# A change to a kernel

A Trainium2 kernel in raw Bass. Each change is traced through the code before it is run; then its result is given, and at the end why.

## The inputs

From the reference program:

~~~python
D_MODEL = 1024
BATCH = 1
SEQ = 256
DEPTH = 2
GRID_W = 64
CTX_LEN = 256
D_MIX = D_MODEL
HEAD_DIM = 64
ATT_W = D_MIX // 2
N_HEADS = ATT_W // HEAD_DIM
N_KV_HEADS = 2
GQA_GROUP = N_HEADS // N_KV_HEADS
KV_W = N_KV_HEADS * HEAD_DIM
CONV_W = D_MIX // 4
FOUR_W = D_MIX - ATT_W - CONV_W
FOUR_HEADS = 4
FOUR_HEAD_DIM = FOUR_W // FOUR_HEADS
CONV_K = 31
WINDOW = 128
BLOCK = 128
ROPE_BASE = 10000.0
EPS = 1e-6
NEG_INF = -1e30
SPLITS = (ATT_W, KV_W, KV_W, ATT_W, CONV_W, CONV_W, CONV_W, FOUR_W, FOUR_W)
IN_W = ATT_W + 2 * KV_W + ATT_W + 3 * CONV_W + 2 * FOUR_W
DEPTH_2 = 1
ROPE_THETA = 10000.0
RMS_EPS = 1e-6
Q_BLOCK = 128
A_HEADS = 8
A_KV_HEADS = 2
IDX_HEADS = 4
IDX_DIM = 64
TOPK_MAX = 256
B_PATTERNS = ((128, 1), (512, 4), (2048, 16))
B_N_GROUPS = 3
B_HEADS = 8
MEM_LEN = 256
M_HEADS = 4
M_HEAD_DIM = 128
BRANCH_WIDTH = 512
N_BRANCHES = 3
MOE_GROUPS = 4
EXPERTS_PER_GROUP = 4
N_EXPERTS = 16
MOE_TOPK = 2
EXPERT_HIDDEN = 512
IN_WIDTH = 6212
def setup_inputs(seed=0):
    out = dict(first_inputs(seed))
    for name, value in second_inputs(seed + 1).items():
        if name != "x":
            out[name + "_2"] = value
    return out
def setup_inputs(seed=0):
    import zlib
    import numpy as np
    out = dict(_drawn_inputs(seed))
    spreads = {}
    factors = {'attn_sink': 8.0,
     'conv_b': 3.333,
     'conv_ln_g': 4.75,
     'conv_ln_b': 3.989,
     'b_four': 4.503,
     'g_mem_2': 8.0,
     'b_gate_2': 2.725,
     'b_group_2': 29.84,
     'b_sub_2': 43.792,
     'g_final_2': 7.774,
     'g_ffn_2': 6.942}
    for name, (base, spread) in spreads.items():
        noise = np.random.default_rng([zlib.crc32(name.encode()), seed]).standard_normal(out[name].shape)
        drawn = base * np.exp(spread * noise) if base else spread * noise
        out[name] = jnp.asarray(drawn.astype(out[name].dtype))
    for name, factor in factors.items():
        out[name] = (out[name] * factor).astype(out[name].dtype)
    return out
~~~

## The kernel

This version passes the check below. Parts that the changes do not touch are left out, as marked.

~~~python
from contextlib import ExitStack
import numpy as np
import concourse.bass as bass
from concourse import mybir
ALU = mybir.AluOpType
ACT = mybir.ActivationFunctionType
AX = mybir.AxisListType
F32 = mybir.dt.float32
P = 128
D = 1024
KT = D // P
SEQ = 256
TT = SEQ // P
DEPTH = 2
HEADS, KVH, HD = 8, 2, 64
# ... lines 16 to 45 left out
SEQUENCE = (("gate", 0, 0, 4), ("ada", 1, 0, 2), ("gate", 1, 0, 4), ("ada", 1, 2, 2), ("gate", 2, 0, 4), ("ada", 2, 0, 2),
            ("gate", 3, 0, 4), ("ada", 2, 2, 2), ("gate", 4, 0, 4), ("gate", 5, 0, 4))
GATES_FROM = ADA_BLOCKS + sum(len(f) for f in FILLS)
FILL_STEPS = ([(what, x, 2 * q) for what, x, a, n in SEQUENCE for q in range(a, a + n)],
# ... lines 50 to 55 left out
    bank = 1 if what == "ada" or x == GATES - 1 else 0
    before = [fill_of(0, *f)[0] for f in FILLS[0][:n - ADA_BLOCKS] if (f[0] == "ada") == bank]
# ... lines 58 to 109 left out
def constants():
# ... lines 111 to 139 left out
    norm = 1.0 / np.sqrt(SEQ * HD)
# ... lines 141 to 154 left out
def build(nc, w_stream, ada_in, x_in, mem_in, cols_in, wfour_in, wsmall_in, c0_in, c1_in, c2_in, slots_in, mv_kept, mem_kept, slots, rows, out):
    ctx = ExitStack()
    with ctx:
# ... lines 158 to 167 left out
        NB = sb("NB", [P, 2048])
        RS, RI, SA = (NB[:, n:n + 512] for n in (0, 512, 1024))
# ... lines 170 to 280 left out
        lin_ready, lin_taken = sem("lin_ready"), sem("lin_taken")
# ... lines 282 to 287 left out
        sq_ready, sq_added = sem("sq_ready"), sem("sq_added")
# ... lines 289 to 292 left out
        NORMS = ["l0", "l1", "fin1", "mix"]
        ffn_in, ffn_scale, tk_ready, tk_in = (sem(n) for n in ("ffn_in", "ffn_scale", "tk_ready", "tk_in"))
        normed = {n: sem(f"normed_{n}") for n in NORMS}
        shifted = {n: sem(f"shifted_{n}") for n in ("l0", "l1")}
# ... lines 297 to 312 left out
        def col(name, i=0, n=1):
            a = COL[name][0] + i
            return cols[:, a:a + n]
        def t0(name):
            return c0[:, slice(*C0[name])]
# ... lines 318 to 324 left out
        def item(q, ks, mask, vs, bank, scale, sink=None, to=None, qs=None):
# ... lines 326 to 363 left out
        STAGES = {"l0": layer_items(0), "l1": layer_items(1), "abm": branch_a() + branch_b() + branch_m()}
        first, scored_first, n, extra = {}, {}, 0, 0
        for name, items in STAGES.items():
# ... lines 367 to 378 left out
        turn = {}
# ... lines 380 to 383 left out
        def _(pe):
            mm, tr = nc.tensor.matmul, nc.tensor.transpose
            at = {"lin": 0, "aux": 0, "block": 0, "sq": 0, "owed": 0, "open": 0}
            def lin_bank(key=None):
                n = at["lin"]
                if n >= 2:
                    pe.wait_ge(lin_taken, n - 1)
                at["lin"] += 1
                if key is not None:
                    turn[key] = n
                return lin[n % 2]
            def aux_bank(key=None):
# ... lines 396 to 399 left out
                if key is not None:
                    turn[key] = n
# ... lines 402 to 420 left out
            def product(dst, rhs, wait_k=None, order=range(KT)):
                w = block_of_weights()
                for n, k in enumerate(order):
                    if wait_k:
                        wait_k(n)
                    m = mm(dst, w[:, k, :], rhs(k), start=n == 0, stop=n == KT - 1)
# ... lines 427 to 430 left out
            def fill(layer, i):
                ns = 2 - layer
                if i < len(FILL_STEPS[layer]):
                    what, x, k0 = FILL_STEPS[layer][i]
                    n, b, taken = fill_of(layer, what, x)
                    bank = sc[:, b, 512:1024]
                    if k0 == 0:
                        pe.wait_ge(fill_taken, taken)
                        if n in (ADA_BLOCKS, ADA_BLOCKS + 2):
                            pe.wait_ge(four_taken, b + 1)
                    if what == "ada":
                        m = ada_step(bank, k0)
                    else:
                        if k0 == 0:
                            filling["w"] = block_of_weights()
                        for k in range(k0, k0 + PER_STEP[layer]):
                            m = mm(bank[:, 0:ns * SEQ], filling["w"][:, k, :], H[:, 0:ns, k, :],
                                   start=k == 0, stop=k == KT - 1)
                            if k < KT - 1:
                                frees(m)
                    if k0 + PER_STEP[layer] == KT:
                        m.then_inc(fill_ready, 1)
                if layer == 0 and i in ADA_TURNS:
# ... lines 454 to 466 stand in the diff
                    mm(bank[:, 0:SEQ], t0("ones_d"), SA[:, x * SEQ:(x + 1) * SEQ], start=True, stop=True).then_inc(lin_ready, 1)
            def memory_keys(layer, sums):
                pe.wait_ge(keys_in, 16 * (layer + 1))
                for x in range(2):
                    w = block_of_weights()
                    for k in range(KT):
                        m = mm(sc[:, x, 0:SEQ], w[:, k, :], H[:, 1, k, :], start=k == 0, stop=k == KT - 1)
                        if k < KT - 1:
                            frees(m)
                        if x == 0 and k == 5:
                            sums()
                    m.then_inc(keys_ready, 1)
            def projected_out(key, rhs, n, wait_k, order=range(KT)):
                for t in range(KT):
                    bank = aux_bank((*key, t))
                    product(bank[:, 0:n], rhs, wait_k if t == 0 else None, order).then_inc(aux_ready, 1)
            def ada_step(bank, k0):
                used_up = at["owed"]
                w = [block_of_weights().rearrange("p k m -> p (k m)") for _ in range(ADA_BLOCKS)]
                for k in range(2):
                    for j in range(ADA_BLOCKS):
                        m = mm(bank[32 * j:32 * j + 32, :], SC[:, k0 + k, :], w[2 * (j // 2) + k][:, j % 2 * 512:j % 2 * 512 + 512],
# ... lines 489 to 492 left out
            def ada_turned(chunk, rows):
                bank = aux_bank(("mod", chunk))
                for c in range(4):
                    m = tr(bank[:, c * P:(c + 1) * P], rows[:, c * P:(c + 1) * P], t0("ident"))
# ... lines 497 to 501 left out
            def token_tiles(key, tiles, after_all=None):
                w = [unit_of_weights() for _ in range(2)]
                for n, (src, tt, width) in enumerate(tiles):
                    bank = lin_bank((*key, n))
                    last = after_all is None and n == len(tiles) - 1
                    for k in range(KT):
                        m = mm(bank[:, 0:width], src[:, k, tt * P:(tt + 1) * P], w[k // 4][:, k % 4, 0:width],
                               start=k == 0, stop=k == KT - 1)
                        if last and k == 3:
# ... lines 511 to 513 left out
                    m.then_inc(lin_ready, 1)
                if after_all:
                    bank, n, rhs = after_all()
                    for k in range(KT):
                        m = mm(bank[:, 0:n], w[k // 4][:, k % 4, 384:512], rhs(k), start=k == 0, stop=k == KT - 1)
                        if k == 3:
                            m.then_inc(unit_free, 1)
                    m.then_inc(lin_ready, 1)
                at["owed"] += 1
            def turn_tile(key, n_done, v, n):
                pe.wait_ge(lin_taken, n_done + 1)
                bank = aux_bank(("turn", key))
                for j in range(n):
                    m = tr(bank[:, j * P:(j + 1) * P], SQ[:, v % 2, j * P:(j + 1) * P], t0("ident"))
                m.then_inc(aux_ready, 1)
            def attention(name, between):
                items, lag = STAGES[name], LAG[name]
                n_pairs = len(items) // 2
                for p in range(n_pairs + lag + 1):
                    if p < n_pairs:
# ... lines 534 to 537 left out
                        for n, k in enumerate(pair[0]["ks"]):
                            b = a + k.shape[-1]
                            for x, it in enumerate(pair):
                                m = mm(sc[:, x, a:b], it["qs"][n], it["ks"][n], start=True, stop=True, skip_group_check=True)
# ... lines 542 to 546 left out
                    if lag <= p < n_pairs + lag:
                        for i in (2 * (p - lag), 2 * (p - lag) + 1):
# ... lines 549 to 552 left out
                            for j in range(nk):
                                if j % 4 == 0:
                                    bank = lin_bank()
                                m = tr(bank[:, j % 4 * P:(j % 4 + 1) * P], buf[:, 1 + j * P:1 + (j + 1) * P], t0("ident"))
                                if j % 4 == 3 or j == nk - 1:
                                    m.then_inc(lin_ready, 1)
                            T_LAST[g] = at["lin"] - 1
                    for q in valued(p, n_pairs, lag):
                        a = 2 * q
                        pair, g = items[a:a + 2], first[name] + a
                        pe.wait_ge(lin_taken, T_LAST[g + 1] + 1)
# ... lines 564 to 567 left out
                        for x, j in turns if pair[0]["bank"][0] != pair[1]["bank"][0] else sorted(turns):
                            m = mm(bank[pair[x]["bank"]], pair[x]["vs"][j], PT[:, (g + x) % TURNED, j * P:(j + 1) * P],
                                   start=j == 0, stop=j == nk - 1)
                        m.then_inc(aux_ready, 1)
            def attended(name):
                pe.wait_ge(aux_taken, V_TURN[first[name] + len(STAGES[name]) - 1] + 1)
            def memory_values(banks, w, tt, ks):
                for k in ks:
                    if tt == 0 and k < 4:
                        pe.wait_ge(mem_scaled, k + 1)
                    m = mm(banks[tt][:, :], MG[:, k, tt * P:(tt + 1) * P], w[:, k % 4, :], start=k == 0, stop=k == KT - 1)
                return m
            def ada_block(b):
# ... lines 581 to 584 left out
                for k in range(KT):
                    c = 32 * (k % 4)
                    m = mm(bank[c:c + 32, :], SC[:, k, :], ADA0[2 * b + k // 4][:, k % 4, :], start=k < 4, stop=k >= 4)
                m.then_inc(fill_ready, 1)
            def ada_folded(b):
                bank = aux_bank(("mod", 0, b))
                pe.wait_ge(fill_taken, b + 1)
                for j in range(4):
                    m = mm(bank[:, 2 * j:2 * j + 2], S1[:, b, 1 + j * P:1 + (j + 1) * P], t0("fold"), start=True, stop=True)
# ... lines 594 to 596 left out
            banks = [lin_bank(("mv", tt)) for tt in range(TT)]
            w = unit_of_weights()
            for tt in range(TT):
                m = memory_values(banks, w, tt, range(4))
            m.then_inc(unit_free, 1)
            pe.wait_ge(c0_in_s, 16)
            pe.wait_ge(sq_added, KT - 1)
            for tt in range(TT):
                mm(sc[:, 0, tt:tt + 1], RS[:, tt * P:(tt + 1) * P], t0("ones_d")[:, 0:1], start=True, stop=True)
            mm(sc[:, 0, 256:512], t0("ones_d"), RS[:, 0:SEQ], start=True, stop=True).then_inc(first_ms, 1)
            w = unit_of_weights()
            memory_values(banks, w, 0, (4, 5))
            pe.wait_ge(sq_added, 2 * (KT - 1))
            at["sq"] = 2
            mm(sc[:, 1, 0:512], t0("ones_d"), SA[:, :], start=True, stop=True).then_inc(first_ms, 1)
            memory_values(banks, w, 0, (6, 7)).then_inc(lin_ready, 1)
            pe.wait_ge(silu_c, 1)
            ada_block(0)
            memory_values(banks, w, 1, (4, 5))
            ada_folded(0)
            memory_values(banks, w, 1, (6, 7)).then_inc(lin_ready, 1)
            at["owed"] += 1
            opened = [lin_bank(("l0", 0)), lin_bank(("l0", 1)), sc[:, 0, 0:512], sc[:, 1, 0:512]]
            w4 = [block_of_weights() for _ in range(4)]
            pe.wait_ge(first_root, 2)
            for b in range(ADA_BLOCKS):
                for t in range(4):
                    for k in (2 * b, 2 * b + 1):
                        shifted_both(k, 0)
                        m = mm(opened[t][:, :], w4[t][:, k, :], H[:, 0:2, k, :], start=k == 0, stop=k == KT - 1)
                    if b == ADA_BLOCKS - 1:
                        m.then_inc(lin_ready if t < 2 else open_ready, 1)
# ... lines 629 to 632 left out
            for layer in range(DEPTH):
                L = f"l{layer}"
                ns = 2 if layer == 0 else 1
                for t in TILES1[4:] if layer == 0 else TILES1:
# ... lines 637 to 639 left out
                    if t == GF + 1:
                        token_tiles((L, "tok"), [(H[:, s], tt, 384 if s < ns else P) for s in range(2) for tt in range(TT)],
                                    lambda: (lin_bank((L, GF + 1)), n, rhs))
                        continue
                    if layer == 0 and t == QQ:
                        pe.wait_ge(consts_in, 3 * 16)
                        for l in range(DEPTH):
                            pe.wait_ge(fill_taken, ADA_BLOCKS - 1 + l)
                            mm(sc[:, l, 512:1024], t1("bc"), wfour[:, l, :, :], start=True, stop=True).then_inc(four_ready, 1)
                            mm(lin_bank(("four", l))[:, :], t1("bs"), wfour[:, l, :, :], start=True, stop=True).then_inc(lin_ready, 1)
                    bank = lin_bank((L, t))
                    product(bank[:, 0:n], rhs,
                            (lambda k: shifted_both(k, 1)) if t == 0 else
                            (lambda k: pe.wait_ge(shifted[L], KT + k + 1)) if layer == 1 and t == KK else None).then_inc(lin_ready, 1)
                n = ns * SEQ
                pe.wait_ge(lin_taken, turn[L, "tok", 3] + 1)
                for s in range(ns):
                    bank = lin_bank((L, "dft", s))
                    for f in range(2):
                        for t in range(TT):
                            m = mm(bank[:, f * 256:(f + 1) * 256], FT[:, s * TT + t, f * P:(f + 1) * P], t1(f"dft{t}"), start=t == 0, stop=t == 1)
                    m.then_inc(lin_ready, 1)
                pe.wait_ge(conv_done, layer + 1)
                bank = aux_bank((L, "mean"))
                for t in range(2):
                    m = mm(bank[:, 0:n], t0("ones_c"), CV[:, t, 0:ns, :], start=t == 0, stop=t == 1)
                m.then_inc(aux_ready, 1)
                pe.wait_ge(lin_taken, turn[L, "dft", ns - 1] + 1)
                for t in range(2):
                    bank, c = aux_bank((L, "four", t)), slice(t * P, (t + 1) * P)
                    even, odd = slice(0, ns * (NYQ + 1)), slice(ns * (NYQ + 1), ns * SEQ)
                    for f in range(2):
                        mm(bank[:, even], WF[:, layer, 0, f, c], CS[:, 0:ns, f, 0:NYQ + 1], start=f == 0, stop=f == 1)
                    for f in range(2):
                        m = mm(bank[:, odd], WF[:, layer, 1, f, c], CS[:, 0:ns, f, NYQ + 1:], start=f == 0, stop=f == 1)
                    m.then_inc(aux_ready, 1)
                pe.wait_ge(conv_sq, layer + 1)
                bank = lin_bank((L, "var"))
                for t in range(2):
                    m = mm(bank[:, 0:n], t0("ones_c"), SQ[:, t, 0:n], start=t == 0, stop=t == 1)
                m.then_inc(lin_ready, 1)
                pe.wait_ge(roped, 5 * (layer + 1))
                pe.wait_ge(open_taken, 2)
                if layer:
                    pe.wait_ge(keys_taken, 2)
# ... lines 685 to 691 stand in the diff
                    if (t - BV) % 4 == 0:
                        token_tiles(("bv", (t - BV) // 4), [(HB[:, tt], 0, 512) for tt in range(TT)])
                    continue
                bank = lin_bank(("in2", t))
                product(bank[:, 0:SEQ], lambda k: H[:, 0, k, :],
                        (lambda k: pe.wait_ge(normed["mix"], k + 1)) if t == 0 else None).then_inc(lin_ready, 1)
                if t == AV + 13:
                    turn_tile(("in2", AV), turn["in2", AV], 0, TT)
                if t == BQ:
                    bank = aux_bank("iw")
                    for tt in range(TT):
                        for k in range(KT):
                            m = mm(bank[:, 4 * tt:4 * tt + 4], H[:, 0, k, tt * P:(tt + 1) * P], wsmall[:, k, 20:24],
                                   start=k == 0, stop=k == KT - 1)
                    m.then_inc(aux_ready, 1)
                if t == BQ + 2:
                    pe.wait_ge(roped, 5 * DEPTH + 8)
                    for tt in range(TT):
                        s, w = IDX_TURN + tt, P * (tt + 1)
                        pe.wait_ge(scores_taken, s - 1)
                        for h in range(4):
                            r = slice(h % 2 * HD, h % 2 * HD + HD)
                            a = h % 2 * 512 + h // 2 * w
                            m = mm(sc[:, s % 2, a:a + w], PR[r, AT[IQ] + h // 2, tt * P:(tt + 1) * P],
# ... lines 716 to 718 left out
            pe.wait_ge(lin_taken, turn["bv", 2, 1] + 1)
            pe.wait_ge(mv_in, 16)
            pe.wait_ge(aux_taken, turn["turn", ("in2", AV)] + 1)
            pe.wait_ge(idx_mask, 1)
            def gate(t, b):
                bank = lin_bank(("gate", t, b))
                product(bank[:, 0:SEQ], lambda k: H[:, 0, k, :]).then_inc(lin_ready, 1)
# ... lines 726 to 731 left out
            for mp in range(4):
                for n in range(max(EARLY, 6 * mp), 6 * mp + 6):
                    gate(*divmod(n, 3))
                if mp == 0:
                    turn["prefetch"] = at["block"] // UNIT + SLOTS
                    attended("abm")
                for b in range(3):
                    w = block_of_weights()
                    for i in range(2):
                        bank = aux_bank(("branch", 2 * mp + i, b))
                        for k in range(4):
                            m = mm(bank[:, 0:SEQ], w[:, 4 * i + k, :], Y[:, 4 * b + k, :], start=k == 0, stop=k == 3)
# ... lines 744 to 746 left out
            def logits_step(k):
                pe.wait_ge(ffn_in, k + 1)
                for tt in range(TT):
                    m = mm(lin[tt][:, 0:20], H[:, 0, k, tt * P:(tt + 1) * P], wsmall[:, k, 0:20], start=k == 0, stop=k == KT - 1)
# ... lines 751 to 753 left out
            def blank(key):
                mm(aux[turn[key] % 2][:, 0:256], t0("ident"), t0("tri"), start=True, stop=True)
            pe.wait_ge(lin_taken, at["lin"])
# ... lines 757 to 764 left out
            pe.wait_ge(aux_taken, turn["out2", KT - 2] + 1)
            blank(("out2", KT - 2))
            logits_step(KT - 1)
            at["sq"] += 1
            pe.wait_ge(sq_added, (KT - 1) * at["sq"])
            for x in range(TT):
                m = mm(sc[:, 1, x:x + 1], SA[:, x * P:(x + 1) * P], t0("ones_d")[:, 0:1], start=True, stop=True)
            m.then_inc(ffn_ms, 1)
            for tt in range(TT):
                if tt:
                    pe.wait_ge(aux_taken, turn["out2", KT - 1] + 1)
                    blank(("out2", KT - 1))
                    pe.wait_ge(ffn_root, 1)
                for k in range(KT):
                    m = tr(sc[:, tt, k * P:(k + 1) * P], H[:, 0, k, tt * P:(tt + 1) * P], t0("ident"))
                m.then_inc(tk_ready, 1)
            pe.wait_ge(aux_taken, turn["out2", KT - 1] + 1)
            blank(("out2", KT - 1))
            def residual(tt):
                for half in range(2):
                    bank = lin_bank()
                    for k in range(4):
                        m = tr(bank[:, k * P:(k + 1) * P], X[:, 0, 4 * half + k, tt * P:(tt + 1) * P], t0("ident"))
                    m.then_inc(lin_ready, 1)
# ... lines 789 to 792 left out
            one, before = t0("tri")[:, P:2 * P], t0("tri")[:, 0:P]
            mm(bank[:, 0:16], before, MK1[:, 0, :], start=True, stop=True)
            mm(bank[:, 16:32], before, MK1[:, 1, :], start=True, stop=False)
            mm(bank[:, 16:32], one, MK1[:, 0, :], start=False, stop=True).then_inc(aux_ready, 1)
            bank = aux_bank("counts")
            for tt in range(TT):
                m = mm(bank[:, 0:16], one, MK1[:, tt, :], start=tt == 0, stop=tt == 1)
            m.then_inc(aux_ready, 1)
            residual(1)
            turn["residual"] = at["lin"]
            pe.wait_ge(aux_taken, turn["places"] + 1)
            blank("places")
            def gather(halves=(0, 1)):
                for half in halves:
                    for k in range(4):
                        for tt in range(TT):
                            a = 4 * half + k
                            m = mm(sc[:, 0, a * P:(a + 1) * P], TK[:, tt, a * P:(a + 1) * P], SEL[:, tt, :],
# ... lines 811 to 816 left out
            pe.wait_ge(lin_taken, at["lin"])
            assert at["owed"] == 0
            def experts(i, late=0, last=False):
                def unit(j):
                    n = PAIR_UNITS * (i if isinstance(i, int) else PAIRS - 1 if last else PAIRS - 2) + j
                    w, landed, rounds = place_of(n)
                    if not last:
# ... lines 824 to 831 left out
                def both(bank, left, n_k, j0, done, between=None):
                    for j in range(n_k // 2):
# ... lines 834 to 836 left out
                        for k in (2 * j, 2 * j + 1):
                            for x in range(2):
                                c = slice(x * CAP, (x + 1) * CAP)
                                m = mm(bank[c, :], left[:, k, c], w(k % 2 * 2 + x), start=k == 0, stop=k == n_k - 1)
# ... lines 841 to 850 left out
                if last:
                    pe.wait_ge(e_sw, 1)
                    for tt in range(TT):
                        m = tr(sc[:, 1, tt * P:(tt + 1) * P], SW[:, tt, :], t0("ident"))
# ... lines 855 to 862 left out
                for k in range(4):
                    m = tr(aux[0][:, k * P:(k + 1) * P], SG[:, k * P:(k + 1) * P], t0("ident"))
                m.then_inc(e_turned, 1)
                if last:
                    for k in range(KT):
                        m = tr(lin[k // 4][:, k % 4 * P:(k % 4 + 1) * P], col("g_last", k).broadcast_to([P, P]), t0("ident"))
# ... lines 869 to 873 left out
                both(aux[0], HT, 4, 10, e_y, scattered_lo if last else None)
            def scattered(half):
                for tt in range(TT):
                    mm(sc[:, tt, half * 512:(half + 1) * 512], SWT[:, tt * P:(tt + 1) * P], YS[:, half * 512:(half + 1) * 512],
# ... lines 878 to 889 left out
            experts(last_pair, turns, last=True)
# ... lines 891 to 893 left out
        def _(sp):
# ... lines 895 to 910 left out
            full = turn["prefetch"] // SLOTS
# ... lines 912 to 915 left out
            for u in range(SLOTS * full, turn["prefetch"]):
                sp.wait_ge(unit_free, u - SLOTS + 1)
                load(u, u % SLOTS)
            sp.wait_ge(aux_ready, V_TURN[first["abm"] + len(STAGES["abm"]) - 1] + 1)
            for n in range(RING_AT - 2):
                sp.dma_start(ASIDE[n], w_stream[BASE + n].rearrange("p b n -> p (b n)")).then_inc(aside_in[n], 16)
            again = turn["prefetch"] // SLOTS + 1
            for u in range(turn["prefetch"], min(head, SLOTS * again)):
# ... lines 924 to 940 left out
            sp.wait_ge(aux_ready, turn["branch", KT - 1, 2] + 1)
# ... lines 942 to 946 left out
            sp.wait_ge(aux_ready, turn["out2", KT - 1] + 1)
# ... lines 948 to 951 left out
            sp.wait_ge(lin_ready, turn["residual"])
# ... lines 953 to 975 left out
        def _(act):
            fn = nc.scalar.activation
            at = {"lin": 0, "sq": 0, "warm": 0}
            def take():
                n = at["lin"]
                at["lin"] += 1
                act.wait_ge(lin_ready, n + 1)
                return lin[n % 2]
# ... lines 984 to 997 left out
            def warm_up(f):
                n = at["warm"]
                at["warm"] += 1
                fn(warm[:, n:n + 1], col("eps"), f)
            def squared_all(src, ns, ready, between={}):
                warm_up(ACT.Sqrt)
                for k in range(KT):
                    ready(k)
                    if k in between:
                        between[k]()
                    if k >= 2:
                        act.wait_ge(sq_added, (KT - 1) * at["sq"] + max(1, k - 2))
                    elif k == 0 and at["sq"]:
                        act.wait_ge(sq_added, (KT - 1) * at["sq"])
                    fn(SQ[:, k % 2, 0:ns * SEQ], src(k), ACT.Square).then_inc(sq_ready, 1)
                at["sq"] += 1
            def squares(name, src, ns, ready, between={}):
# ... lines 1015 to 1021 stand in the diff
                sinks = sum(x["sink"] is not None for n_, its in STAGES.items() for x in its if first[n_] < first[name])
                for p in range(n_pairs + lag + 1):
                    between(2 * p)
                    for x in range(2):
                        if lag <= p < n_pairs + lag:
                            i = 2 * (p - lag) + x
                            it, g = items[i], first[name] + i
                            if g >= TURNED:
                                act.wait_ge(aux_ready, V_TURN[g - TURNED] + 1)
                            for a in range(0, it["w"], 512):
                                b = min(a + 512, it["w"])
                                fn(PT[:, g % TURNED, a:b], take()[:, 0:b - a], ACT.Copy).then_inc(lin_taken, 1)
                        if p < n_pairs:
                            it, g = items[2 * p + x], first[name] + 2 * p + x
                            act.wait_ge(bias_ready, g + 1)
# ... lines 1037 to 1043 left out
                            fn(e, e, ACT.Exp, bias=ST[:, n, 1:2], scale=it["scale"],
# ... lines 1045 to 1048 left out
            def fill(layer, i):
                if i < len(FILL_STEPS[layer]) and FILL_STEPS[layer][i][2] + PER_STEP[layer] == KT:
                    what, x, _ = FILL_STEPS[layer][i]
                    n, b, _ = fill_of(layer, what, x)
                    act.wait_ge(fill_ready, n + 1)
                    bank = sc[:, b, 512:1024]
                    if what == "ada":
                        fn(SQ[:, x - 1, :], bank, ACT.Copy).then_inc(fill_taken, 1)
                    else:
                        ns = 2 - layer
                        fn(P1[:, GA + x, 0:ns, :], bank[:, 0:ns * SEQ], ACT.Copy).then_inc(fill_taken, 1)
# ... lines 1060 to 1062 left out
            fn(SC[:, :, 0:2], col("c", 0, 16).rearrange("p (k s) -> p k s", s=2), ACT.Silu).then_inc(silu_c, 1)
# ... lines 1064 to 1067 left out
            fn(RV[:, 0, :], sc[:, 0, 0:TT], ACT.Sqrt, bias=col("eps")).then_inc(first_root, 1)
            fn(RT[:, 0, :], sc[:, 0, 256:512], ACT.Sqrt, bias=col("eps")).then_inc(mem_root, 1)
            act.wait_ge(gains_made, 2)
            fn(GG[:, 1, :], GG[:, 0, :], ACT.Sqrt, bias=col("eps")).then_inc(gains_root, 1)
            act.wait_ge(first_ms, 2)
            fn(RS[:, :], sc[:, 1, 0:512], ACT.Sqrt, bias=col("eps")).then_inc(first_root, 1)
# ... lines 1074 to 1077 left out
            fn(MO[:, 0, :], take()[:, :], ACT.Copy, scale=RV[:, 1, 0:1]).then_inc(lin_taken, 1)
            ada_block(0)
            fn(MO[:, 1, :], take()[:, :], ACT.Copy, scale=RV[:, 1, 1:2]).then_inc(lin_taken, 1)
            for b in range(ADA_BLOCKS):
                act.wait_ge(mod_ready, b + 1)
                for k in (2 * b, 2 * b + 1):
                    act.wait_ge(normed["l0"], 2 * k + 2)
                    fn(H[:, 1, k, :], H[:, 1, k, :], ACT.Identity, bias=MOD[:, 0, k, 1:2], scale=GS[:, k, 1:2]).then_inc(shifted["l0"], 1)
                if b < ADA_BLOCKS - 1:
                    ada_block(b + 1)
                if b == 1:
                    act.wait_ge(lin_taken, TT)
# ... lines 1090 to 1095 left out
            def memory_again():
                act.dma_start(H[:, 1, :, :].rearrange("p k n -> p (k n)"), mem_kept).then_inc(keys_in, 16)
# ... lines 1098 to 1101 left out
            for layer in range(DEPTH):
                L = f"l{layer}"
                ns = 2 if layer == 0 else 1
                if layer == 1:
                    squares(L, lambda k: X[:, 0:2, k, :], 2, lambda k: act.wait_ge(aux_taken, turn["l0", "out", k] + 1))
                    act.wait_ge(gains_ready, 2)
                    for i, (k, s) in enumerate((k, s) for streams in NORM_ORDER[1] for k in range(KT) for s in streams):
                        act.wait_ge(normed[L], i + 1)
                        fn(H[:, s, k, :], H[:, s, k, :], ACT.Identity, bias=MOD[:, 1, k, s:s + 1],
                           scale=GS[:, k, s:s + 1]).then_inc(shifted[L], 1)
                if layer == 1:
                    copied_keys(0)
                for t in TILES1:
# ... lines 1115 to 1120 left out
                    if t == GF + 1:
                        act.wait_ge(mv_stored, 16)
                        act.wait_ge(mem_stored, 16)
                        for s in range(2):
                            for tt in range(TT):
                                x, bank = s * TT + tt, take()
# ... lines 1127 to 1129 left out
                                ins.then_inc(lin_taken, 1)
                        if layer == 1:
                            memory_again()
                    if layer == 0 and t == QQ:
                        for l in range(DEPTH):
                            act.wait_ge(four_ready, l + 1)
                            fn(WF[:, l, 0, :, :].rearrange("p f n -> p (f n)"), sc[:, l, 512:1024], ACT.Copy).then_inc(four_taken, 1)
                            fn(WF[:, l, 1, :, :].rearrange("p f n -> p (f n)"), take()[:, :], ACT.Copy).then_inc(lin_taken, 1)
                    if layer == 0 and t in (CA, CA + 1):
                        act.wait_ge(open_ready, t - CA + 1)
                        fn(P1[:, t, 0:2, :], sc[:, t - CA, 0:512], ACT.Copy).then_inc(open_taken, 1)
                        continue
                    bank = take()[:, 0:n * SEQ]
                    ins = fn(P1[:, t, 0:n, :], bank, ACT.Sigmoid if t < CA else ACT.Copy)
                    if t in ROPED1:
                        ins = half_turned(bank)
                    ins.then_inc(lin_taken, 1)
                n = ns * SEQ
                for s in range(ns):
                    fn(CS[:, s, :, :].rearrange("p f n -> p (f n)"), take()[:, :], ACT.Copy).then_inc(lin_taken, 1)
                warm_up(ACT.Sqrt)
# ... lines 1151 to 1163 stand in the diff
                            act.wait_ge(conv_norm, layer + 1)
                            for t in range(2):
                                v_ = CV[:, t, 0:ns, :]
                                fn(v_, v_, ACT.Silu, bias=col(f"ln_b{layer}", t), scale=col(f"ln_g{layer}", t)).then_inc(conv_act, 1)
                        g = P1[:, GA + k, 0:ns, :]
                        fn(g, g, ACT.Silu).then_inc(gates_act, 1)
                attention(L, between)
            act.wait_ge(aux_ready, V_TURN[first["l1"] + len(STAGES["l1"]) - 1] + 1)
            act.dma_start(MVT.rearrange("p t n -> p (t n)"), mv_kept).then_inc(mv_in, 16)
            warm_up(ACT.Sqrt)
            act.wait_ge(gains_root, 1)
            for k in range(KT):
                act.wait_ge(aux_taken, turn["l1", "out", k] + 1)
                if k >= 2:
                    act.wait_ge(sq_added, (KT - 1) * at["sq"] + max(1, k - 2))
                elif k == 0:
                    act.wait_ge(sq_added, (KT - 1) * at["sq"])
                fn(SQ[:, k % 2, 0:SEQ], X[:, 0, k, :], ACT.Square, scale=GG[:, 1, k:k + 1])
                fn(SQ[:, k % 2, SEQ:512], X[:, 0, k, :], ACT.Square).then_inc(sq_ready, 1)
            at["sq"] += 1
            fn(RS[:, 0:SEQ], take()[:, 0:SEQ], ACT.Sqrt, bias=col("eps_eps")).then_inc(lin_taken, 1)
            fn(RS[:, SEQ:512], take()[:, 0:SEQ], ACT.Sqrt, bias=col("eps")).then_inc(lin_taken, 1)
            act.dma_start(cb[:, 0:N_C2], c2_in).then_inc(c2_in_s, 16)
            copied_keys(1)
            for t in range(IN2):
                if t == AV:
                    fn(SQ[:, 0, 0:SEQ], take()[:, 0:SEQ], ACT.Copy).then_inc(lin_taken, 1)
                elif BV <= t < BV + 12:
                    if t % 4 < TT:
                        c = slice((t - BV) // 4 * 512, (t - BV) // 4 * 512 + 512)
                        fn(BVT[:, t % 4, c], take()[:, :], ACT.Copy).then_inc(lin_taken, 1)
                else:
                    bank, to = take()[:, 0:SEQ], PR[:, AT[t], :]
# ... lines 1197 to 1201 left out
                    ins.then_inc(lin_taken, 1)
# ... lines 1203 to 1209 left out
            for t in range(KT):
                for b in range(3):
                    g = GT(t, b)
                    if 3 * t + b < EARLY:
                        fn(g, g, ACT.Sigmoid, bias=col("b_gate", b * KT + t)).then_inc(gates_in, 1)
                    else:
                        fn(g, take()[:, 0:SEQ], ACT.Sigmoid, bias=col("b_gate", b * KT + t)).then_inc(lin_taken, 1)
            warm_up(ACT.Sqrt)
            for k in range(KT):
                act.wait_ge(aux_taken, turn["out2", k] + 1)
                if k >= 2:
                    act.wait_ge(sq_added, (KT - 1) * at["sq"] + max(1, k - 2))
                fn(SQ[:, k % 2, 0:SEQ], X[:, 0, k, :], ACT.Square).then_inc(sq_ready, 1)
                fn(H[:, 0, k, :], X[:, 0, k, :], ACT.Copy, scale=col("g_ffn", k)).then_inc(ffn_in, 1)
            at["sq"] += 1
            act.wait_ge(ffn_ms, 1)
            fn(RV[:, 0, :], sc[:, 1, 0:TT], ACT.Sqrt, bias=col("eps")).then_inc(ffn_root, 1)
# ... lines 1227 to 1231 left out
            for tt in range(TT):
                for half in range(2):
                    fn(XT[:, tt, half * 512:(half + 1) * 512], take()[:, :], ACT.Copy).then_inc(lin_taken, 1)
# ... lines 1235 to 1245 left out
            def experts(i, last=False):
                act.wait_ge(e_first, i + 1)
                fn(SG, lin[0][:, :], ACT.Silu).then_inc(e_silu, 1)
                if not last:
# ... lines 1250 to 1252 left out
                if not last:
# ... lines 1254 to 1259 left out
            experts(last_pair, last=True)
            warm_up(ACT.Sqrt)
# ... lines 1262 to 1268 left out
            for tt in range(TT):
                act.wait_ge(f_scale, tt + 1)
                act.wait_ge(squared, TT + tt + 1)
                fn(SS[:, 3, tt:tt + 1], SS[:, 1, tt:tt + 1], ACT.Sqrt, bias=SS[:, 2, tt:tt + 1], scale=1.0 / D).then_inc(f_rms, 1)
# ... lines 1273 to 1277 left out
        def _(pool):
# ... lines 1279 to 1283 left out
            for name in ("l0", "l1"):
                for i, it in enumerate(STAGES[name]):
# ... lines 1286 to 1315 left out
        def _(dve):
            v = nc.vector
            at = {"aux": 0, "step": 0, "sq": 0}
# ... lines 1319 to 1324 left out
            def take(key=None):
                n = at["aux"]
                assert key is None or turn[key] == n, (key, turn[key], n)
                at["aux"] += 1
                dve.wait_ge(aux_ready, n + 1)
                return aux[n % 2]
            def add_squares(ks, ns, total=SA):
                for k in ks:
                    if k < 1:
                        continue
                    n = (KT - 1) * at["sq"] + k
                    dve.wait_ge(sq_ready, KT * at["sq"] + k + 1)
                    if k > 1:
                        dve.wait_ge(sq_added, n - 1)
                    c = slice(0, ns * SEQ)
                    v.tensor_tensor(total[:, c], total[:, c] if k > 1 else SQ[:, 0, c], SQ[:, k % 2, c], ALU.add).then_inc(sq_added, 1)
                    if k == KT - 1:
# ... lines 1342 to 1349 stand in the diff
                    after(step(v.reciprocal(RI[:, c], RS[:, c])))
                    for k in range(KT):
                        for s in streams:
                            v.tensor_tensor(H[:, s, k, :], X[:, s, k, :], RI[:, s * SEQ:(s + 1) * SEQ],
                                            ALU.mult).then_inc(normed[L], 1)
                dve.wait_ge(normed[L], 2 * KT)
            def modulation(chunk):
                bank = take(("mod", chunk)).rearrange("p (c j s) -> p c j s", c=4, j=ADA_BLOCKS)
                tiles = slice(16 * chunk, 16 * (chunk + 1))
                for s in range(2):
                    ins = v.tensor_tensor(MODF[:, tiles, s].rearrange("p (j c) -> p c j", c=4), bank[:, :, :, s],
                                          col("b_ada0", 16 * chunk, 16).rearrange("p (j c) -> p c j", c=4), ALU.add)
                ins.then_inc(aux_taken, 1)
                dve.wait_ge(aux_taken, at["aux"])
            def modulation_of(b):
                two = [P, 2, 2]
                bank = take(("mod", 0, b))[:, 0:8].rearrange("p (j s) -> p j s", s=2)
                shift, scale = (slice(a + 2 * b, a + 2 * b + 2) for a in (0, KT))
                def wide(name, a):
                    return col(name, a, 2).rearrange("p (t o) -> p t o", o=1).broadcast_to(two)
# ... lines 1370 to 1375 left out
            def gains(layer):
                for s in range(2):
                    v.scalar_tensor_tensor(out=GS[:, :, s], in0=MOD[:, layer, KT:2 * KT, s], scalar=1.0,
                                           in1=col(f"norm_g{layer}", 0, KT), op0=ALU.add, op1=ALU.mult).then_inc(gains_ready, 1)
            ropes = [0]
            def rope(key, x, cos, sin, halves=False):
                b = ropes[0] % 2
                ropes[0] += 1
                dve.wait_ge(lin_taken, turn[key] + 1)
# ... lines 1385 to 1392 left out
            def attention(name, between=lambda i: None):
                items, lag = STAGES[name], LAG[name]
# ... lines 1395 to 1406 left out
                def read(p):
                    for i in (2 * p, 2 * p + 1):
                        it, s, g = items[i], scored_first[name] + i, first[name] + i
                        if i >= HELD or g >= HELD and name != "abm":
                            dve.wait_ge(lin_ready, T_LAST[g - HELD] + 1)
# ... lines 1412 to 1419 left out
                for p in range(n_pairs + lag + 2):
# ... lines 1421 to 1424 left out
                    for q in valued(p - 1, n_pairs, lag):
                        it = items[2 * q]
                        v.tensor_copy(it["to"], take()[:, 0:it["to"].shape[-1]]).then_inc(aux_taken, 1)
# ... lines 1428 to 1431 left out
            v.tensor_scalar(SK[:, :], col("sink", 0, 16), float(HD) ** 0.5, None, ALU.mult).then_inc(sinks_ready, 1)
            v.tensor_tensor(GG[:, 0, :], col("final_g", 0, KT), col("final_g", 0, KT), ALU.mult).then_inc(gains_made, 1)
            v.tensor_tensor(GG[:, 2, :], col("final_g", 0, KT), col("g_mix", 0, KT), ALU.mult).then_inc(gains_made, 1)
            for layer in range(DEPTH):
                L = f"l{layer}"
                ns = 2 if layer == 0 else 1
                n = ns * SEQ
                if layer == 0:
                    dve.wait_ge(mem_first, 16)
                    for k in range(KT):
                        v.tensor_scalar(MG[:, k, :], MR[:, k, :], col("g_mem", k), None, ALU.mult).then_inc(mem_scaled, 1)
                    add_squares(range(KT), 1, RS)
# ... lines 1444 to 1447 left out
                    for s in range(2):
                        n_inverse = step(v.reciprocal(RI[:, s * SEQ:(s + 1) * SEQ], RS[:, s * SEQ:(s + 1) * SEQ]))
                    for b in range(ADA_BLOCKS):
                        after(n_inverse)
                        for k in (2 * b, 2 * b + 1):
                            for s in range(2):
                                v.tensor_tensor(H[:, s, k, :], X[:, s, k, :], RI[:, s * SEQ:(s + 1) * SEQ], ALU.mult).then_inc(normed[L], 1)
                        modulation_of(b)
                        dve.wait_ge(normed[L], 4 * (b + 1))
# ... lines 1457 to 1459 left out
                        if b == 0:
                            dve.wait_ge(mem_root, 1)
                            inverted = step(v.reciprocal(RT[:, 1, :], RT[:, 0, :]))
                            dve.wait_ge(lin_ready, TT)
# ... lines 1464 to 1471 left out
                else:
                    dve.wait_ge(lin_taken, turn[L, CA + 1] + 1)
                dve.wait_ge(pads_ready, 1)
                last = {}
                for t in range(2):
                    last[t] = step(v.tensor_tensor(U[:, t, 0:ns, PAD:PAD + SEQ], P1[:, CA + t, 0:ns, :], P1[:, CB + t, 0:ns, :], ALU.mult))
                taps = [(k, t) for k in range(CONV_K) for t in range(2)]
                def conv(n_taps):
                    for _ in range(min(n_taps, len(taps))):
                        k, t = taps.pop(0)
                        after(last[t])
                        w, u = col(f"conv_w{layer}", t * CONV_K + k), U[:, t, 0:ns, k:k + SEQ]
                        if k == 0:
                            ins = v.tensor_scalar(CV[:, t, 0:ns, :], u, w, col(f"conv_b{layer}", t), ALU.mult, ALU.add)
# ... lines 1486 to 1488 left out
                        if taps:
                            last[t] = step(ins)
# ... lines 1491 to 1495 left out
                for t in ROPED1:
                    conv(9)
                    rope((L, t), P1[:, t, 0, :], t1("cos"), t1("sin"))
                conv(len(taps))
                bank = take((L, "mean"))
# ... lines 1501 to 1507 left out
                for t in range(2):
                    bank, y, b = take((L, "four", t)), YB[:, 6 + t, 0:ns, :], col(f"b_four{layer}", t)
# ... lines 1510 to 1516 left out
                def conv_normed():
                    dve.wait_ge(lin_taken, turn[L, "var"] + 1)
                    after(step(v.reciprocal(RI[:, 0:n], RS[:, 0:n])))
# ... lines 1520 to 1522 left out
                def between(p):
# ... lines 1524 to 1527 left out
                    n_pairs = len(STAGES[L]) // 2
# ... lines 1529 to 1537 left out
                attention(L, between)
# ... lines 1539 to 1551 left out
            for name, c, dst, gain in (("mix", slice(0, SEQ), H[:, 0], GG[:, 2, :]),
                                       ("fin1", slice(SEQ, 512), X[:, 0], col("final_g", 0, KT))):
                dve.wait_ge(lin_taken, turn[name] + 1)
# ... lines 1555 to 1558 left out
            dve.wait_ge(normed["fin1"], KT)
            for t in range(IN2):
# ... lines 1561 to 1564 left out
                elif t == AV + 13:
                    v.tensor_copy(AVT[:, :, :], take(("turn", ("in2", AV)))[:, 0:SEQ].rearrange("p (t n) -> p t n", t=TT)).then_inc(aux_taken, 1)
                if t == BQ - 1:
                    v.tensor_copy(IW[:, :, 0:4], take("iw")[:, 0:8].rearrange("p (t n) -> p t n", t=TT)).then_inc(aux_taken, 1)
# ... lines 1569 to 1601 left out
            for mp in range(4):
                for b in range(3):
                    for t in (2 * mp, 2 * mp + 1):
                        if 3 * t + b >= EARLY:
                            dve.wait_ge(lin_taken, turn["gate", t, b] + 1)
# ... lines 1607 to 1609 left out
                        v.tensor_tensor(g, take(("branch", t, b))[:, 0:SEQ], g, ALU.mult).then_inc(aux_taken, 1)
# ... lines 1611 to 1621 left out
            for t in range(KT):
                v.tensor_tensor(X[:, 0, t, :], take(("out2", t))[:, 0:SEQ], X[:, 0, t, :], ALU.add).then_inc(aux_taken, 1)
# ... lines 1624 to 1630 left out
            for tt in range(TT):
                v.scalar_tensor_tensor(out=RF["logits"][:, tt, :], in0=lin[tt][:, 0:20], scalar=RV[:, 1, tt:tt + 1],
                                       in1=col("b_route", 0, 20), op0=ALU.mult, op1=ALU.add).then_inc(logits_taken, 1)
# ... lines 1634 to 1685 left out
            v.tensor_reduce(CN[:, 0:1], take("counts")[:, 0:16], AX.X, ALU.max).then_inc(aux_taken, 1)
# ... lines 1687 to 1751 left out
            def experts(i, last=False):
# ... lines 1753 to 1760 left out
                if last:
                    dve.wait_ge(e_swt, 1)
                    v.tensor_copy(SWT, sc[:, 1, 0:SEQ]).then_inc(e_swt_in, 1)
                    dve.wait_ge(lin_taken, turn["residual"])
# ... lines 1765 to 1903 left out
~~~

## The check

Each version is built for the chip and then run in the instruction-level simulator with its race detector on. The run must end, and the outputs must be finite and agree with the reference within bounds. A version can fail by a data race, a semaphore race, a deadlock, NaN or inf, wrong values, a read of memory that it has not written, or a refusal by the build. The simulator fills memory that was never written with NaN and refuses most reads of bytes that still belong to an earlier tile.

## Change 1, to the kernel above

~~~diff
--- before.py
+++ after.py
@@ -454,13 +454,8 @@
                     c = ADA_TURNS[i]
                     pe.wait_ge(fill_taken, ADA_BLOCKS + FILLS[0].index(("ada", c)) + 1)
                     ada_turned(c, SQ[:, c - 1, :])
-            def mean_square(name, ns):
-                bank = lin_bank(name)
-                at["sq"] += 1
-                pe.wait_ge(sq_added, (KT - 1) * at["sq"])
-                mm(bank[:, 0:ns * SEQ], t0("ones_d"), SA[:, 0:ns * SEQ], start=True, stop=True).then_inc(lin_ready, 1)
-            def mean_squares_mix():
-                banks = [lin_bank("mix"), lin_bank("fin1")]
+            def mean_squares(*names):
+                banks = [lin_bank(name) for name in names]
                 at["sq"] += 1
                 pe.wait_ge(sq_added, (KT - 1) * at["sq"])
                 for x, bank in enumerate(banks):
@@ -685,7 +680,7 @@
                 attention(L, lambda i: fill(layer, i))
                 projected_out((L, "out"), lambda k: YB[:, k, 0:ns, :], n, lambda n: pe.wait_ge(gated, KT * layer + n + 1),
                               MIX_ORDER)
-                memory_keys(layer, mean_squares_mix if layer else lambda: mean_square("l1", 2))
+                memory_keys(layer, lambda: mean_squares(*(("mix", "fin1") if layer else (("l1", 0), ("l1", 1)))))
             HB = H[:, 0].rearrange("p k (i two) -> p two k i", two=TT)
             for t in range(IN2):
                 if BV <= t < BV + 12:
@@ -1015,7 +1010,8 @@
                 squared_all(src, ns, ready, between)
                 if KT in between:
                     between[KT]()
-                fn(RS[:, 0:ns * SEQ], take()[:, 0:ns * SEQ], ACT.Sqrt, bias=col("eps")).then_inc(lin_taken, 1)
+                for s in range(ns):
+                    fn(RS[:, s * SEQ:(s + 1) * SEQ], take()[:, 0:SEQ], ACT.Sqrt, bias=col("eps")).then_inc(lin_taken, 1)
             def attention(name, between):
                 items, lag = STAGES[name], LAG[name]
                 n_pairs = len(items) // 2
@@ -1151,13 +1147,16 @@
                 fn(RS[:, 0:n], take()[:, 0:n], ACT.Sqrt, bias=col("eps")).then_inc(lin_taken, 1)
                 warm_up(ACT.Exp)
                 gate_steps = drain(len(STAGES[L]) // 2)
+                assert layer or len(FILL_STEPS[0]) <= 2 * (len(STAGES[L]) // 2)
                 def between(i):
-                    if i == 2 * (len(STAGES[L]) // 2) - 1:
+                    last = 2 * (len(STAGES[L]) // 2) - 1
+                    if i != last:
+                        fill(layer, i)
+                    if i == last + 2:
                         warm_up(ACT.Silu)
-                    fill(layer, i)
-                    if layer == 0 and i == len(FILL_STEPS[0]) - 1:
-                        memory_again()
-                    if i == 2 * (len(STAGES[L]) // 2):
+                        fill(layer, last)
+                        if layer == 0:
+                            memory_again()
                         act.wait_ge(fill_taken, ADA_BLOCKS + len(FILLS[0]) + layer * len(FILLS[1]))
                     for k in gate_steps.get(i, ()):
                         if k == 4:
@@ -1342,8 +1341,8 @@
                         at["sq"] += 1
             def norm_both(layer):
                 L = f"l{layer}"
-                dve.wait_ge(lin_taken, turn[L] + 1)
                 for streams in NORM_ORDER[layer]:
+                    dve.wait_ge(lin_taken, turn[L, streams[-1]] + 1)
                     if streams == (1,):
                         dve.wait_ge(keys_ready, 2)
                     c = slice(streams[0] * SEQ, (streams[-1] + 1) * SEQ)
~~~

### Trace

1. The hunks, in order.
   - PE, 454: `mean_square` and `mean_squares_mix` become `mean_squares(*names)`. It takes one `lin` turn per name and reads SA in halves of SEQ = 256 columns.
   - PE, 685: layer 0 passes the names `("l1", 0)` and `("l1", 1)`; layer 1 still passes `"mix"` and `"fin1"`.
   - ACT, 1015: the closing root of `squares` becomes `ns` roots, one per taken bank, into RS[:, 0:256] and RS[:, 256:512].
   - ACT, 1151: in `between`, the last fill, the Silu warm-up, `memory_again` and the `fill_taken` wait move to `i == last + 2`.
   - DVE, 1342: the single wait on `turn[L]` becomes a wait per entry of `NORM_ORDER[layer]` on `turn[L, streams[-1]]`.

2. Bank turns of `mean_squares` in layer 0. Let the first of its turns be a. `lin_bank` gives turn a after `lin_taken >= a - 1`, and turn a+1 after `lin_taken >= a`. Can PE stall there on a take that ACT makes only later? Turn a-1 belongs to earlier work, the attention transposes, which ACT copies from `take()` with `.then_inc(lin_taken, 1)` before it reaches `squares` of layer 1. ACT needs neither mean square in order to free turn a-1. The two turns have opposite parity, so they use both `lin` banks. That closes.

3. Matmul contents. The loop body ends in `mm(bank[:, 0:SEQ], t0("ones_d"), SA[:, x * SEQ:(x + 1) * SEQ], ...)` with `then_inc(lin_ready, 1)`. Trip x = 0 reads columns 0:256 and trip x = 1 reads 256:512. With ns = 2 that covers the 512 columns that the old single matmul covered. `at["sq"]` still rises once per call, and the wait is `(KT - 1) * at["sq"]`, unchanged. The sums are the same, now in two banks.

4. ACT's side. `squares(L, ..., 2, ...)` in layer 1 now runs s = 0: `take()` waits `lin_ready >= a + 1`, writes RS[:, 0:256], `lin_taken` becomes a + 1. Then s = 1 writes RS[:, 256:512] and `lin_taken` becomes a + 2. Two turns on PE meet two takes on ACT, so the counters agree. The printed call of `squares` is the layer 1 one. Each operand is a PSUM read of 256 fp32 columns into SBUF, which ScalarE may do. That closes.

5. The key names. `lin_bank(key)` does `turn[key] = n`. Before the change the key was the string `"l1"`, which nothing else printed uses. Now the keys are the tuples `("l1", 0)` and `("l1", 1)`. Does any other line write those keys? In the layer loop, `L = f"l{layer}"` and `bank = lin_bank((L, t))` runs for `t in TILES1` when layer is 1. The product there has `(lambda k: shifted_both(k, 1)) if t == 0`. In layer 0 the loop starts at `TILES1[4:]`, and the four skipped tiles are opened earlier with `lin_bank(("l0", 0)), lin_bank(("l0", 1))` and two `sc` banks, which ACT empties as CA and CA + 1. So tiles 0 and 1 are among the first four of TILES1, and layer 1 runs the full list. `lin_bank(("l1", 0))` and `lin_bank(("l1", 1))` are therefore called again for the input projection of layer 1.

6. Which value does DVE see? The body for PE is traced first, and later bodies read `turn` as a finished table: SP uses `turn["prefetch"]` and DVE uses `turn[L, CA + 1]`. PE's trace writes `turn["l1", 0] = a` at the end of layer 0, then overwrites it with tile 0's turn in layer 1. `memory_keys` puts its products in `sc`, and the next `lin` turn after a+1 is a+2 at the earliest. Thus `turn["l1", 0] >= a + 2`, and likewise for `turn["l1", 1]`. No assert guards this: the one in DVE's `take` concerns `aux` keys only.

7. Following DVE in `norm_both(1)`. The first entry of `NORM_ORDER[1]` has `streams[-1]` equal to 0 or 1. Either way the wait reads `lin_taken >= turn["l1", s] + 1`, at least a + 3. After the two roots of step 4, `lin_taken` stands at a + 2. The take that would raise it to a + 3 is that of a layer 1 input tile.

8. Following ACT. After `squares` it waits `gains_ready >= 2`, then for i = 0 runs `act.wait_ge(normed[L], i + 1)`, that is `normed["l1"] >= 1`. Only after all 16 of these does it reach `for t in TILES1` and its `take()`. `normed["l1"]` is incremented only in `norm_both`, by the `tensor_tensor` that writes H, behind the DVE wait of step 7. So DVE waits for ACT's tile take, and ACT waits for DVE's first normalised tile.

9. Could PE or another engine break the ring? Tile 0's product runs with `shifted_both(k, 1)`, whose body is left out; its name and its layer 0 use tie it to `shifted`, which ACT increments after `normed`. Even if PE ran ahead, ACT would not take the tile. Printed `lin_taken` increments in this stretch are all on ACT. The ring closes with no dependence on timing.

10. The `between` hunk. Let n be the number of pairs in layer 0's stage. `last` = 2n - 1, and the moved block runs at i = 2n + 1. The trip p = n calls `between(2n)`; the call for the odd index is in left-out lines 1045 to 1048. The last fill of layer 0 may now follow the gates listed at 2n, and the `fill_taken` wait comes one index later. The new assert bounds the steps in layer 0 so that none lies at or beyond 2n. Could a gate at 2n touch a P1 tile not yet known written? `gate_steps` comes from `drain`, which is left out, so this stays undecided.

11. Weighing. The bank split, the column halves and ACT's takes agree. The key collision does not: `turn["l1", 0]` and `turn["l1", 1]` name later tiles by the time DVE reads them, and the resulting wait lies behind work that needs DVE itself. The stall is met on every schedule, at the start of layer 1, before any doubtful effect of the moved fill could reach an output. The forecast is that DVE and ACT wait on each other for ever there.

Verdict before the run: it deadlocks (chance of passing: 4 in 100).

### Result

The version deadlocked.

~~~text
DeadlockException: Deadlock detected!
simulate(): machine quiescent with 72 timeline(s) still parked — deadlock:
  core 0 I-4613: parked on SemWait { wait: SyncWait { sync_type: semaphore, id: 189, ant_name: Some("normed_l1"), wait_mode: sem_ge_imm, wait_value: Some(1), wait_reg: None }, receive_overhead_ns: 8 }
[cut]
~~~

## Trying a fix

Steps 5 to 8 found this fault. The cut message shows one of 72 parked timelines: `normed_l1` at least 1, semaphore 189, which matches step 8's first `act.wait_ge(normed[L], i + 1)`. The repair must give the two mean-square turns keys that no projection tile writes.

~~~diff
--- before.py
+++ after.py
@@ -681,5 +681,5 @@
                 projected_out((L, "out"), lambda k: YB[:, k, 0:ns, :], n, lambda n: pe.wait_ge(gated, KT * layer + n + 1),
                               MIX_ORDER)
-                memory_keys(layer, lambda: mean_squares(*(("mix", "fin1") if layer else (("l1", 0), ("l1", 1)))))
+                memory_keys(layer, lambda: mean_squares(*(("mix", "fin1") if layer else (("l1", "ms", 0), ("l1", "ms", 1)))))
             HB = H[:, 0].rearrange("p k (i two) -> p two k i", two=TT)
             for t in range(IN2):
@@ -1343,5 +1343,5 @@
                 L = f"l{layer}"
                 for streams in NORM_ORDER[layer]:
-                    dve.wait_ge(lin_taken, turn[L, streams[-1]] + 1)
+                    dve.wait_ge(lin_taken, turn[L, "ms", streams[-1]] + 1)
                     if streams == (1,):
                         dve.wait_ge(keys_ready, 2)
~~~

With a the first mean-square turn, the DVE waits become a + 1 and a + 2, which the two roots in `squares` reach before ACT waits on `normed["l1"]`. No printed key has "ms" in second place, and the patch adds no turn or instruction. The remaining risk is the moved `fill_taken` wait: if the left-out `drain` lists a gate at index 2n, that gate now runs ahead of it. The wait was moved on purpose, so this is less likely. Chance of passing: 83 in 100.

The patched version passed the check.

The pass confirms that separate keys break the ring. The patch cures the fault: DVE now waits for a + 1 and a + 2, with no added order and no part of the change given up. That both values occur rests on `NORM_ORDER`, which is left out; whatever order it gives, no wait there exceeds a + 2. The forecast's doubt about a gate at 2n rested on the left-out `drain`; the pass covers the moved hunk together with the rest, so neither that hunk nor the split roots are proven alone, and the patched version was not run on a chip.

## Why change 1 failed

The rule comes from the code: `turn` is one dictionary, `lin_bank(key)` does `turn[key] = n`, and DVE's body reads the value that PE's whole trace leaves behind. Before the change the key was the plain string `"l1"`, distinct from every `(L, t)`, and that alone protected the wait.

A chip would hang as well (not run): by the Trainium skill's page on hangs, an unsatisfiable set of semaphore waits is a usual cause of one, and these waits are in the program itself.

The trace in hindsight. The forecast was right. Steps 5 to 8 decide the case and hold: step 6's bound of a + 2 stands, and so does step 7's a + 3 against ACT's a + 2. Step 5 inferred from `TILES1[4:]` and `opened` that tiles 0 and 1 are in TILES1, whose definition is left out. The doubt in step 10 about the moved fill is settled for the simulator only: the patched version leaves that hunk alone and passes.

To carry over. When a change renames or splits a key in a table that is filled during one engine's trace and read by another's, check every other writer of that key, loop-built tuples included, and which value remains when the reader looks.
